# A change to a kernel

A Trainium2 kernel in raw Bass. Each change is traced through the code before it is run; then its result is given, and at the end why.

## The inputs

From the reference program:

~~~python
D_MODEL = 1024
BATCH = 1
SEQ = 256
DEPTH = 2
CHUNK = 64
Q_BLOCK = 128
ROPE_THETA = 10000.0
EPS = 1e-6
A_HEADS = 4
A_HEAD_DIM = 64
A_V_DIM = 2 * A_HEAD_DIM
B_HEADS = 8
B_KV_HEADS = 2
B_HEAD_DIM = 64
WINDOW = 128
WINDOW_CHUNKS = WINDOW // CHUNK
A_Q = A_HEADS * 2 * A_HEAD_DIM
A_K = A_HEADS * 2 * A_HEAD_DIM
A_V = A_HEADS * A_V_DIM
B_Q = B_HEADS * B_HEAD_DIM
B_K = B_KV_HEADS * B_HEAD_DIM
B_V = B_KV_HEADS * B_HEAD_DIM
L0_IN = A_Q + A_K + A_V + B_Q + B_K + B_V
L0_OUT = A_V + B_Q
L0_SPLIT = (A_Q, A_Q + A_K, A_Q + A_K + A_V, A_Q + A_K + A_V + B_Q,
            A_Q + A_K + A_V + B_Q + B_K)
C_HEADS = 16
C_Q_RANK = 256
C_KV_RANK = 128
C_NOPE = 64
C_ROPE = 32
C_V = 64
C_QK = C_NOPE + C_ROPE
C_IN = C_Q_RANK + C_KV_RANK + C_ROPE
C_OUT = C_HEADS * C_V
D_FF = 2816
N_EXPERTS = 8
TOP_K = 2
D_FF_EXPERT = 3584
kernel_name = "hybrid_diff_swa_mla_moe_trunk"
_drawn_inputs = setup_inputs
def setup_inputs(seed: int = 0) -> dict:
    key = jax.random.key(seed)
    ks = jax.random.split(key, 32)
    def w(k, shape, fan_in):
        return jax.random.normal(k, shape, jnp.float32) * fan_in ** -0.5
    def gain(k, n):
        return 1.0 + 0.05 * jax.random.normal(k, (n,), jnp.float32)
    return {
        "x": jax.random.normal(ks[0], (BATCH, SEQ, D_MODEL), jnp.float32),
        "l0_norm_attn": gain(ks[1], D_MODEL),
        "l0_w_in": w(ks[2], (D_MODEL, L0_IN), D_MODEL),
        "l0_a_q_norm": gain(ks[3], A_HEAD_DIM),
        "l0_a_k_norm": gain(ks[4], A_HEAD_DIM),
        "l0_a_lambda": 0.1 * jax.random.normal(ks[5], (4, A_HEAD_DIM), jnp.float32),
        "l0_a_subln": gain(ks[6], A_V_DIM),
        "l0_b_q_norm": gain(ks[7], B_HEAD_DIM),
        "l0_b_k_norm": gain(ks[8], B_HEAD_DIM),
        "l0_b_sinks": 0.5 * jax.random.normal(ks[9], (B_HEADS,), jnp.float32),
        "l0_w_out": w(ks[10], (L0_OUT, D_MODEL), L0_OUT),
        "l0_norm_ffn": gain(ks[11], D_MODEL),
        "l0_ffn_w_gu": w(ks[12], (D_MODEL, 2 * D_FF), D_MODEL),
        "l0_ffn_w_down": w(ks[13], (D_FF, D_MODEL), D_FF),
        "l1_norm_attn": gain(ks[14], D_MODEL),
        "l1_c_w_in": w(ks[15], (D_MODEL, C_IN), D_MODEL),
        "l1_c_q_lora_norm": gain(ks[16], C_Q_RANK),
        "l1_c_kv_lora_norm": gain(ks[17], C_KV_RANK),
        "l1_c_w_uq": w(ks[18], (C_Q_RANK, C_HEADS * C_QK), C_Q_RANK),
        "l1_c_w_ukv": w(ks[19], (C_KV_RANK, C_HEADS * (C_NOPE + C_V)), C_KV_RANK),
        "l1_c_q_norm": gain(ks[20], C_QK),
        "l1_c_k_norm": gain(ks[21], C_QK),
        "l1_c_w_out": w(ks[22], (C_OUT, D_MODEL), C_OUT),
        "l1_norm_ffn": gain(ks[23], D_MODEL),
        "l1_router": w(ks[24], (D_MODEL, N_EXPERTS), D_MODEL),
        "l1_exp_w_gu": w(ks[25], (N_EXPERTS, D_MODEL, 2 * D_FF_EXPERT), D_MODEL),
        "l1_exp_w_down": w(ks[26], (N_EXPERTS, D_FF_EXPERT, D_MODEL), D_FF_EXPERT),
    }
def setup_inputs(seed=0):
    import zlib
    import numpy as np
    out = dict(_drawn_inputs(seed))
    spreads = {}
    factors = {'l0_b_q_norm': 4.691,
     'l0_b_k_norm': 4.711,
     'l0_b_sinks': 8.0,
     'l1_c_q_lora_norm': 3.955,
     'l1_c_kv_lora_norm': 3.08,
     'l1_c_q_norm': 8.0,
     'l1_c_k_norm': 4.146}
    for name, (base, spread) in spreads.items():
        noise = np.random.default_rng([zlib.crc32(name.encode()), seed]).standard_normal(out[name].shape)
        drawn = base * np.exp(spread * noise) if base else spread * noise
        out[name] = __import__('jax').numpy.asarray(drawn.astype(out[name].dtype))
    for name, factor in factors.items():
        out[name] = (out[name] * factor).astype(out[name].dtype)
    return out
~~~

## The kernel

This version passes the check below. Parts that the changes do not touch are left out, as marked.

~~~python
import math
import numpy as np
import concourse.bass as bass
from concourse import mybir
from contextlib import ExitStack
P = 128
D = 1024
SEQ = 256
NT = SEQ // P
KC = D // P
CHUNK = 64
EPS = 1e-6
A_HEADS, A_MAPS, HD, A_VD = 4, 2, 64, 128
B_HEADS, B_KV = 8, 2
ZA_Q, ZA_K, ZA_V = 0, 512, 1024
ZB_Q, ZB_K, ZB_V = 1536, 2048, 2176
L0_IN = 2304
N_QK_A, N_QK_B = 16, 10
C_HEADS, C_NOPE, C_ROPE, C_V = 16, 64, 32, 64
C_QK = C_NOPE + C_ROPE
# ... lines 21 to 26 left out
COLS = 512
RING = 6
SLOTS = 3
PIECE = 2048
def dense_pieces(name, rows, cols, order=None):
    out = []
    for n in order or range(-(-cols // COLS)):
        w = min(COLS, cols - n * COLS)
        step = min(rows // P, PIECE // w)
# ... lines 36 to 44 stand in the diff
IN1 = dense_pieces("w_in1", D, C_IN)
UQ = dense_pieces("w_uq", C_QR, C_HEADS * C_QK)
UKV = [("w_ukv", 0, 0, 1, 2048)]
OUT1 = dense_pieces("w_out1", D, D)
# ... lines 49 to 54 left out
        for kind in ("ffn_g", "ffn_u"):
# ... lines 56 to 75 left out
NU = len(EXP)
# ... lines 77 to 105 left out
SPLIT_BLOCKS = len(BLOCK0) - 2
# ... lines 107 to 119 left out
    return max(i0 for i0 in GATHERS if i0 <= i)
# ... lines 121 to 128 left out
    return uses[-1] if uses else None
def scatters_before(p, i):
    if p == 0:
        return 4 * sum(at < i for at in SCATTER_AT) + (4 if i > NE else 0)
# ... lines 133 to 142 stand in the diff
LO_AHEAD = {"AB": {2: (0, 0), 3: (0, 1)}, "C": {4: (0, 0), 5: (0, 1)}}
LO_LATE = {"AB": ((1, 0), (1, 1)), "C": ((1, 0), (1, 1))}
U0 = len(STREAM)
SLAB_HOMES = 15
# ... lines 147 to 156 left out
PLACE_AT = [(FREE_HOME, 2), (14, 1), (RING_PAIRS[0], 2), (15, 2), (17, 1), (RING_PAIRS[1], 2)]
# ... lines 158 to 160 left out
assert sum(n for _, n in PLACE_AT) == HOMES + len(EARLY) + 1
# ... lines 162 to 169 left out
        for q, (_, n) in enumerate(PLACE_AT):
# ... lines 171 to 175 left out
TRANSFERS = transfers()
TRANSFER_OF = [j for j, (_, m0, m1) in enumerate(TRANSFERS) for _ in range(m0, m1)]
assert len(TRANSFER_OF) == NE * NU
def home_of(m):
    q, m0, _ = TRANSFERS[TRANSFER_OF[m]]
# ... lines 181 to 198 left out
X_NORM0, X_MERGE0, X_NORM1 = 0, 4, 8
# ... lines 200 to 208 left out
def piece_halves(u):
    name, _, c0, c1, w = STREAM[u]
# ... lines 211 to 225 left out
R_NORM0, R_QK0, R_SUB, R_NORM1, R_NORM2, R_LORA, R_KQ1, R_NORM3 = 0, 2, 10, 12, 14, 16, 18, 22
R_COLS = [1, 1] + [n for n in IN0_HEADS for _ in range(NT)] + [4, 4, 1, 1, 1, 1, 2, 2, 16, 16, 16, 16, 1, 1]
R_OFF = [sum(R_COLS[:i]) for i in range(len(R_COLS))]
def build(nc, A):
    f32, f32r, i32 = mybir.dt.float32, mybir.dt.float32r, mybir.dt.int32
    ALU, ACT, AX = mybir.AluOpType, mybir.ActivationFunctionType, mybir.AxisListType
    ctx = ExitStack()
    with ctx:
# ... lines 234 to 253 left out
        ident = sb("ident", [P, P])
        stat = sb("stat", [P, sum(R_COLS)])
# ... lines 256 to 311 left out
        qkT0 = arena2[:, 0:13 * SEQ].rearrange("p (s n) -> p s n", s=13)
# ... lines 313 to 332 left out
        sq = arena3[:, 0:1024]
# ... lines 334 to 353 left out
        tab0 = tabs[:, 0:1024].rearrange("p (k t c d) -> p k t c d", k=4, t=NT, c=2)
        tab1 = [o.rearrange("p (t c) -> p t c", t=NT) for o in (misc[:, 0:128], tabs[:, 0:128])]
        PS = ctx.enter_context(nc.psum_tensor("PS", [P, 8, COLS], f32))
        def bank(b):
            return PS[:, b, :]
# ... lines 359 to 372 left out
        used = sem("pieces_used")
# ... lines 374 to 378 left out
        squared = sem("squared")
# ... lines 380 to 392 left out
        evacuated = sem("evacuated")
        qk_normed = sem("qk_normed")
        qk_transposed = sem("qk_transposed")
        qkT_ready = sem("qkT_ready")
        scored = sem("scored")
        first_tile = sem("first_tile_done")
        qkT_copied = sem("qkT_copied")
# ... lines 400 to 458 left out
        def _(sp):
# ... lines 460 to 521 left out
            def main_pass():
                e, at = 0, 0
                freed = [None] * PLACES
                for q, m0, m1 in TRANSFERS:
                    k, count = PLACE_AT[q]
                    tables = k == SLAB_HOMES and freed[q] is None
# ... lines 528 to 573 left out
        def _(pool):
            steps = [0]
            def link(ins):
                steps[0] += 1
                ins.then_inc(pool_step, 1)
                pool.wait_ge(pool_step, steps[0])
# ... lines 580 to 617 left out
            for t in range(NT):
                pool.wait_ge(evacuated, 11 + t)
                pool.wait_ge(squared, 17 + t)
# ... lines 621 to 634 left out
            pool.wait_ge(qk_normed, 6)
# ... lines 636 to 640 left out
            pool.tensor_tensor(zt[:, :, C_NOPE:], zt[:, :, C_NOPE:], tmp, ALU.add).then_inc(last_rotated, 1)
# ... lines 642 to 648 left out
        def _(a):
            steps = [0]
            def link(ins):
                steps[0] += 1
                ins.then_inc(act_step, 1)
                a.wait_ge(act_step, steps[0])
            def split_part(u, k):
                if k == 0:
                    a.wait_ge(ring_loaded[u % RING], 16 * (u // RING + 1))
                    if u >= SLOTS:
                        a.wait_ge(used, u - SLOTS + 1)
                halves = piece_halves(u)
                for o0, o1, g in halves[k]:
                    hi, src = w_hi[:, u % SLOTS, o0:o1], ring[:, ring_slot(u), o0:o1]
# ... lines 663 to 670 left out
            def split_ahead(u):
                v = u + SLOTS
                if v < U0:
                    split_piece(v, piece_floats(STREAM[v]))
            def after(u, task=None):
                if task is not None:
                    a.wait_ge(used, u + 1)
                    task()
                split_ahead(u)
            def split_bank(i, dst, src):
                a.wait_ge(transposed, i + 1)
                a.activation(dst, src, ACT.Copy).then_inc(hi_split, 1)
# ... lines 683 to 686 left out
                for c in range(4 * g, 4 * g + 4):
                    ins = a.activation(hT_hi[:, c, t * P:(t + 1) * P], bank(b)[:, (c % 4) * P:(c % 4 + 1) * P], ACT.Copy,
                                       scale=gains[:, c:c + 1])
                ins.then_inc(hi_split, 1)
# ... lines 691 to 697 stand in the diff
                    a.wait_ge(bias_ready, s0 // 2 + i + 1)
                    if kind == "C" and i == 3:
                        a.wait_ge(last_rotated, 1)
                    elif kind == "C" and i == 5:
                        a.wait_ge(qk_transposed, 24)
                    elif i >= 2 and not (kind == "C" and i == 2):
                        a.wait_ge(probs_transposed, s0 + (4 if kind == "C" and i == 4 else 2 * i - 2))
                        if kind == "C" and i > 5:
                            a.wait_ge(probs_summed, i - 5)
                    sm = small[kind][:, i % (2 if kind == "AB" else 4), :]
                    for s in range(2):
# ... lines 709 to 711 left out
                        for m in range(2):
                            o, c = 2 * m + s, 4 * j + 2 * s + m
                            ins = a.activation(probs_of(kind, i)[:, s, m, :], scores_of(kind, i)[:, m, s, :], ACT.Exp,
                                               bias=sm[:, 4 + o:5 + o], scale=q_scale[:, 0, t, c:c + 1],
                                               accum_out=sm[:, 8 + o:9 + o] if kind == "AB" or t == 0 else None)
                        ins.then_inc(exp_done, 1)
                def copy_probs(j):
                    t, p = j // 8, j % 8
                    nb = (t + 1) * (1 if kind == "AB" and p < 4 else 2)
                    a.wait_ge(probs_transposed, s0 + j + 1)
                    if j >= 2:
                        a.wait_ge(pv_done, s0 + j - 1)
# ... lines 724 to 726 left out
                    if kind == "AB" and p == 5 and t == 0:
                        a.wait_ge(pv_done, s0 + 8 * t + 4)
# ... lines 729 to 732 left out
                        ins.then_inc(squared, 1)
# ... lines 734 to 736 left out
                def steps_of_heads():
# ... lines 738 to 754 left out
                    split_part(ahead[0] + SLOTS, 1)
# ... lines 756 to 758 left out
                    split_part(ahead[1] + SLOTS, 0)
                    split_part(ahead[1] + SLOTS, 1)
                    copies(7)
                exps(0)
# ... lines 763 to 769 stand in the diff
                        exps(j + 2)
                    if j in HI_AHEAD[kind]:
                        i, k = HI_AHEAD[kind][j]
                        split_part(ahead[i] + SLOTS, k)
# ... lines 774 to 779 left out
                if kind == "C":
                    split_ahead(ahead[2])
            a.dma_start(ident[:, :], A["ident"]).then_inc(ident_loaded, 16)
# ... lines 783 to 797 left out
            def evacuate(dst, b, scale):
                a.activation(dst, b, ACT.Copy, scale=scale).then_inc(evacuated, 1)
            for i, (_, n, c0, c1, w) in enumerate(IN0):
                def task():
                    q = IN0_ORDER.index(n)
                    for t in range(NT):
                        if q == 0:
                            a.wait_ge(rstd_ready, R_NORM0 + t + 1)
                        dst, src = z[:, t, n * COLS:n * COLS + w], bank((4 + 2 * q + t) % 8)[:, 0:w]
                        if n * COLS == ZB_Q:
                            dst = dst.rearrange("p (s m d) -> p m s d", s=4, m=2)
                            src = src.rearrange("p (m s d) -> p m s d", s=4, m=2)
                        evacuate(dst, src, stat[:, R_OFF[R_NORM0 + t]:R_OFF[R_NORM0 + t] + 1])
                    if q < 4:
                        a.wait_ge(evacuated, 2 * q + 2)
                        for t in range(NT):
# ... lines 814 to 827 stand in the diff
                        a.wait_ge(lam_exp, 1)
# ... lines 829 to 835 stand in the diff
                    split_ahead(i)
            def copy_heads(i, dst, b):
# ... lines 838 to 849 stand in the diff
            split_half(X_NORM1, 0, 0, 2)
            split_half(X_NORM1 + 1, 1, 0, 3)
            split_ahead(f0 - 2)
            split_half(X_NORM1 + 2, 0, 1, 2)
# ... lines 854 to 857 left out
            split_ahead(f0 - 1)
            for i, (name, k, c0, c1, w) in enumerate(FFN):
# ... lines 860 to 890 left out
            for t in range(NT):
                if t == 0:
                    a.wait_ge(first_tile, F_IN1)
                else:
                    a.wait_ge(used, first(IN1) + len(IN1))
# ... lines 896 to 900 left out
                a.wait_ge(evacuated, 11 + t)
                o = R_OFF[R_LORA + t]
                for c0, c1, acc in ((0, C_QR, stat[:, o:o + 1]), (C_QR, C_QR + C_KVR, stat[:, o + 1:o + 2]),
                                    (C_QR + C_KVR, C_IN, k_rope[:, t, 64:65])):
                    ins = a.activation(hflat[:, C_IN * t + c0:C_IN * t + c1], z1[:, t, c0:c1], ACT.Square,
                                       accum_out=acc)
                ins.then_inc(squared, 1)
                split_ahead(first(IN1) + t)
            for t in range(NT):
# ... lines 910 to 912 left out
                else:
                    a.wait_ge(used, first(UKV) + 1)
                kb = k1[:, t, :].rearrange("p (s n) -> p s n", n=C_QK)
                o = R_OFF[R_LORA + t]
                for n in range(4):
                    src = bank(4 * t + n).rearrange("p (s n) -> p s n", n=C_NOPE + C_V)
                    a.activation(kb[:, 4 * n:4 * n + 4, 0:C_NOPE], src[:, :, 0:C_NOPE], ACT.Copy,
                                 scale=stat[:, o + 1:o + 2]).then_inc(k_ready, 1)
# ... lines 921 to 923 left out
                a.activation(k_sq.rearrange("p (s n) -> p s n", n=C_NOPE), kb[:, :, 0:C_NOPE], ACT.Square)\
                    .then_inc(squared, 1)
                if t == 0:
                    split_ahead(first(UKV))
            def query_copies(t):
# ... lines 929 to 931 left out
                else:
                    a.wait_ge(used, first(UQ) + len(UQ))
                o = R_OFF[R_LORA + t]
                for n in range(3):
                    a.activation(q1[t][:, n * COLS:(n + 1) * COLS], bank(4 * t + n), ACT.Copy,
                                 scale=stat[:, o:o + 1]).then_inc(q_evac, 1)
            def query_squares(t):
# ... lines 939 to 941 left out
                a.activation(q_sq[t], q1[t].rearrange("p (b n) -> p b n", b=2), ACT.Square).then_inc(q_squared, 1)
            def last_values():
                vb = v1[:, 1, :].rearrange("p (s n) -> p s n", n=C_V)
                o = R_OFF[R_LORA + 1]
                for n in range(4):
                    src = bank(4 + n).rearrange("p (s n) -> p s n", n=C_NOPE + C_V)
# ... lines 948 to 950 left out
            def transposed_heads(t, q, groups):
                for g in groups:
                    src = bank(HEAD_BANKS[t, q][g])[0:C_QK, :].rearrange("p (s n) -> p s n", s=4)
                    a.wait_ge(qk_transposed, 8 + 8 * t + 4 * q + g + 1)
                    a.activation((kT1, qT1)[q][0:C_QK, 4 * g:4 * g + 4, t * P:(t + 1) * P], src, ACT.Copy,
                                 scale=gains[0:C_QK, G_QK:G_QK + 1] if q else 1.0).then_inc(qkT_ready, 1)
# ... lines 957 to 1085 left out
        def _(v):
            steps = [0]
            def link(ins):
                steps[0] += 1
                ins.then_inc(dve_step, 1)
                v.wait_ge(dve_step, steps[0])
            def split_part(u, k):
                halves = piece_halves(u)
                v.wait_ge(hi_ready, 2 * u + (k + 1 if len(halves) == 2 else 2))
                for o0, o1, g in halves[k]:
                    lo, src = w_lo[:, u % SLOTS, o0:o1], ring[:, ring_slot(u), o0:o1]
# ... lines 1097 to 1106 left out
            def split_ahead(u):
                w = u + SLOTS
                if w < U0:
                    split_piece(w, piece_floats(STREAM[w]))
# ... lines 1111 to 1132 left out
            def norm_mean(r, nsq, t):
                v.wait_ge(squared, nsq + t + 1)
                mean_square(r + t, 1.0 / D)
            def rotate(zt, nh, width, lead, half, cos, sin, between=None):
                s = zt.rearrange("p (s n) -> p s n", n=width)
                tmp = rope_tmp[:, 0:nh * 2 * half].rearrange("p (s n) -> p s n", n=2 * half)
                link(v.tensor_tensor(tmp[:, :, 0:half], s[:, :, lead + half:lead + 2 * half],
                                     bc(sin[:, 0:half], 1, nh), ALU.mult))
                link(v.tensor_tensor(tmp[:, :, half:2 * half], s[:, :, lead:lead + half],
                                     bc(sin[:, half:2 * half], 1, nh), ALU.mult))
                if between:
                    between()
                link(v.tensor_tensor(s[:, :, lead:], s[:, :, lead:], bc(cos, 1, nh), ALU.mult))
                return v.tensor_tensor(s[:, :, lead:], s[:, :, lead:], tmp, ALU.add)
            def query_scale(t, c0, r, nh, scale):
                s = stat[:, R_OFF[r]:R_OFF[r] + nh]
                link(v.tensor_scalar(q_scale[:, 0, t, c0:c0 + nh], s, scale, None, ALU.mult))
                link(v.tensor_scalar(q_scale[:, 1, t, c0:c0 + nh], s, -scale, None, ALU.mult))
            def attention(s0, kind, ahead, i0):
                def front(i):
# ... lines 1153 to 1157 left out
                    v.wait_ge(scored, s0 // 2 + i + 1)
                    ins = v.memset(sc[0:CHUNK, :, :, nk - CHUNK:nk], NEG)
                    if kind == "AB" and j >= 2:
# ... lines 1161 to 1167 left out
                        v.wait_ge(bias_ready, s0 // 2 + i + 1)
# ... lines 1169 to 1176 left out
                def back(i):
# ... lines 1178 to 1181 left out
                    v.wait_ge(exp_done, s0 + 2 * i + 2)
                    if kind == "C":
                        if t == 1:
                            v.tensor_reduce(fields[:, 2], probs_of(kind, i).rearrange("p s m n -> p m s n"),
                                            AX.X, ALU.add).then_inc(probs_summed, 1)
# ... lines 1187 to 1192 left out
                    else:
# ... lines 1194 to 1196 left out
                        for s in range(2):
                            p0, p1 = probs[:, i % 2, s, 0, 0:nk], probs[:, i % 2, s, 1, 0:nk]
                            v.scalar_tensor_tensor(out=p0, in0=p1, scalar=sm[:, 28 + s:29 + s], in1=p0,
                                                   op0=ALU.mult, op1=ALU.add).then_inc(probs_ready, 1)
# ... lines 1201 to 1204 left out
                def sub_mean(t):
                    v.wait_ge(squared, 11 + t)
                    v.wait_ge(sums_kept, 2 * t + 2)
                    sub = stat[:, R_OFF[R_SUB + t]:R_OFF[R_SUB + t] + A_HEADS]
                    v.scalar_tensor_tensor(out=sub, in0=sub, scalar=1.0 / A_VD, in1=rinv[:, t, 8:8 + A_HEADS],
                                           op0=ALU.mult, op1=ALU.add).then_inc(ms_ready, 1)
                def final(t, g):
                    v.wait_ge(pv_done, s0 + 8 * t + 4 * g + 4)
# ... lines 1213 to 1247 left out
                if kind == "C":
                    first_steps()
                else:
                    front(0)
# ... lines 1252 to 1257 stand in the diff
                        split_half(i0, 0, 0, 5)
                    if j in LO_AHEAD[kind]:
                        i, k = LO_AHEAD[kind][j]
                        split_part(ahead[i] + SLOTS, k)
                    if kind == "AB" and j + 2 < 8:
                        front(j + 2)
                    if kind == "AB" and j == 5:
                        split_half(i0, 0, 0, 5)
                    if kind == "AB" and j == 6:
                        v.wait_ge(pv_done, s0 + 12)
# ... lines 1268 to 1270 left out
                        v.tensor_reduce(stat[:, o:o + A_HEADS], h[:, 1, 512:1024].rearrange("p (s n) -> p s n", n=A_VD),
                                        AX.X, ALU.add).then_inc(squared, 1)
# ... lines 1273 to 1285 left out
            def add_residual(t, n, b):
                xs = x[:, t, n * COLS:(n + 1) * COLS]
                v.tensor_tensor(xs, xs, b, ALU.add).then_inc(x_updated, 1)
            def residual(pieces, k, between):
                u0 = first(pieces)
                v.wait_ge(early_out, 1 if pieces is OUT0 else 2)
# ... lines 1292 to 1297 left out
                v.wait_ge(used, u0 + len(pieces))
# ... lines 1299 to 1304 left out
                split_piece(u, piece_floats(STREAM[u]))
            gained_half(0, 1, 1)
            gained_half(1, 1, 3)
            split_ahead(0)
# ... lines 1309 to 1315 stand in the diff
                link(v.tensor_tensor(gains[:, G_QK:G_QK + 1], gains[:, G_QK:G_QK + 1], gains[:, G_QK + 1:G_QK + 2], ALU.mult))
                link(v.tensor_scalar(sinks[:, 1, :], sinks[:, 0, :], -1.0, None, ALU.mult))
                v.wait_ge(padded, 1)
                link(v.tensor_tensor(rw_gained[:, :, 0:NE], rw, bc(gains[:, G_MOE:G_MOE + KC], 2, NE), ALU.mult))
                v.wait_ge(tab_in, 16 * 2)
                link(v.tensor_tensor(rope_tmp[:, 0:HD], raw_lam[:, 0, :], raw_lam[:, 1, :], ALU.mult))
                link(v.tensor_tensor(rope_tmp[:, HD:2 * HD], raw_lam[:, 2, :], raw_lam[:, 3, :], ALU.mult))
                v.tensor_reduce(lam[:, 0:2], rope_tmp[:, 0:2 * HD].rearrange("p (k n) -> p k n", k=2), AX.X, ALU.add)\
                    .then_inc(lam_exp, 1)
                v.wait_ge(lam_exp, 1)
                v.wait_ge(tabs_built, 1)
            def chunk_heads(t, q):
                n = IN0_ORDER[q]
                return z[:, t, n * COLS:n * COLS + IN0_HEADS[q] * HD]
# ... lines 1330 to 1372 stand in the diff
            attention(0, "AB", range(len(IN0) - LATE, len(IN0)), X_MERGE0)
            f0 = first(FFN)
            def halves1():
                split_half(X_NORM1, 0, 0, 2)
                split_half(X_NORM1 + 1, 1, 0, 3)
            residual(OUT0, F_OUT0, halves1)
            split_ahead(f0 - 2)
# ... lines 1380 to 1384 left out
            def silu_gate(k, t, w):
                v.wait_ge(sig_ready, 2 * k + t + 1)
                v.scalar_tensor_tensor(out=act[:, t, 0:w], in0=sig[:, t, 0:w], scalar=1.0, in1=bank(t)[:, 0:w],
                                       op0=ALU.add, op1=ALU.mult).then_inc(silu_step, 1)
# ... lines 1389 to 1392 left out
            for i, (name, k, c0, c1, w) in enumerate(FFN):
# ... lines 1394 to 1400 left out
                def first_silus():
                    v.wait_ge(first_tile, F_UP)
                    silu_up(k, 0, w)
                    v.wait_ge(used, f0 + i + 1)
# ... lines 1405 to 1426 left out
            def add_ffn(t, n):
                if t + n < 2:
                    v.wait_ge(first_tile, F_FFN + 2 * t + n)
                else:
                    v.wait_ge(used, f0 + len(FFN))
# ... lines 1432 to 1445 left out
            for t in range(NT):
# ... lines 1447 to 1449 left out
                v.wait_ge(squared, 17 + t)
# ... lines 1451 to 1456 left out
            def key_sums(t):
                r = R_KQ1 + t
                s = stat[:, R_OFF[r]:R_OFF[r] + C_HEADS]
                v.wait_ge(squared, 19 + t)
                v.wait_ge(key_rotated, t + 1)
                link(v.tensor_reduce(s, k_sq.rearrange("p (s n) -> p s n", n=C_NOPE), AX.X, ALU.add))
                v.tensor_scalar(s, s, k_rope[:, t, 64:65], 1.0 / C_QK, ALU.add, ALU.mult).then_inc(ms_ready, 1)
            def key_heads(t):
# ... lines 1465 to 1469 left out
                v.tensor_tensor(kb[:, :, C_NOPE:], bc(k_rope[:, t, 0:C_ROPE], 1, C_HEADS), bc(s, 2, C_ROPE), ALU.mult)\
                    .then_inc(qk_normed, 1)
            def values(t):
                vb = v1[:, t, :].rearrange("p (s n) -> p s n", n=C_V)
                o = R_OFF[R_LORA + t]
                for n in range(4):
                    src = bank(4 * t + n).rearrange("p (s n) -> p s n", n=C_NOPE + C_V)
# ... lines 1477 to 1486 left out
            def query_heads(t, between):
# ... lines 1488 to 1490 left out
                return rotated.then_inc(qk_normed, 1)
            def transposed_heads(t, q, g):
                src = bank(HEAD_BANKS[t, q][g])[0:C_QK, :].rearrange("p (s n) -> p s n", s=4)
                dst = (kT1, qT1)[q][0:C_QK, 4 * g:4 * g + 4, t * P:(t + 1) * P]
# ... lines 1495 to 1724 left out
            with v.If(most > 0):
                for p in range(1, PASSES):
# ... lines 1727 to 1732 left out
                    else:
                        v.tensor_scalar(sorted_slot, sorted_slot, -float(CAP), None, ALU.add).then_inc(router_step, 1)
# ... lines 1735 to 1741 left out
        def _(pe):
# ... lines 1743 to 1746 left out
            def keep_clock(b, n):
                for _ in range(n):
                    pe.matmul(bank(b), hT_hi[:, 0, 0:P], hT_hi[:, 0:2, :].rearrange("p c n -> p (c n)"),
                              start=True, stop=True)
            def idle_clock(b, n, w=COLS):
                for _ in range(n):
                    pe.matmul(bank(b)[:, 0:w], idle[:, 0:P], idle[:, 0:w], start=True, stop=True)
            def transpose_half(src, t, g, b):
                for c in range(4):
                    cc = 4 * g + c
                    ins = pe.transpose(bank(b)[:, c * P:(c + 1) * P], src[:, t, cc * P:(cc + 1) * P], ident[:, :])
# ... lines 1758 to 1766 stand in the diff
                    ins.then_inc(used, 1)
            def piece_products(u, t, out):
                return chunk_products(u, t, out, STREAM[u][2], STREAM[u][3])
            def chunk_products(u, t, out, k0, k1):
                c0, w = STREAM[u][2], STREAM[u][4]
                s = u % SLOTS
                for c in range(k0, k1):
                    o = (c - c0) * w
# ... lines 1775 to 1778 left out
            def attention(s0, kind, pieces, i0, heads=None):
                m0, u0 = s0 // 4, first(pieces)
                def scores(i):
                    t = i // 4
                    nk = P * (t + 1)
                    if kind == "C" and i < 3:
                        pe.wait_ge(qkT_ready, 8 + i)
                    elif kind == "C" and i == 3:
                        pe.wait_ge(qkT_copied, 6)
                    elif kind == "C" and i < 6:
                        pe.wait_ge(qkT_ready, 9 + i)
# ... lines 1790 to 1795 stand in the diff
                            if kind == "AB":
                                r = slice(m * HD, (m + 1) * HD)
                                q = qkT0[r, p if p < 4 else 8 + p - 4, t * P:(t + 1) * P]
                                kk = qkT0[r, 4 + p if p < 4 else 12, 0:nk]
# ... lines 1800 to 1804 left out
                def transposes(i):
# ... lines 1806 to 1809 left out
                    else:
                        pe.wait_ge(exp_done, s0 + i + 1)
                    if i >= 2:
                        pe.wait_ge(probsT_ready, s0 + i - 1)
                    elif kind == "C":
                        pe.wait_ge(qkT_ready, 11 + i)
                    for m in range(maps):
                        for b in range(t + 1):
                            j = m * (t + 1) + b
                            ins = pe.transpose(bank(2 + i % 2)[:, j * P:(j + 1) * P],
                                               probs_of(kind, i // 2)[:, i % 2, m, b * P:(b + 1) * P], ident[:, :])
                    ins.then_inc(probs_transposed, 1)
# ... lines 1822 to 1827 stand in the diff
                        pe.wait_ge(merged, m0 + 1)
                    if i == 12 and kind == "AB":
                        pe.wait_ge(lo_split, i0 + 1)
                    maps = 1 if kind == "AB" and p < 4 else 2
                    for m in range(maps):
                        if kind == "AB" and p < 4:
                            out = bank(4)[:, p * P:(p + 1) * P]
                            col, w = ZA_V + p * A_VD, A_VD
                        elif kind == "AB":
# ... lines 1837 to 1854 left out
                def first_steps():
# ... lines 1856 to 1859 left out
                    pe.wait_ge(exp_done, s0 + 4)
# ... lines 1861 to 1867 left out
                    pe.wait_ge(exp_done, s0 + 8)
                    heads(1, 1, range(2, 4))
                    outputs(2)
                    step(3)
                    scores(5)
                    outputs(3)
                scores(0)
# ... lines 1875 to 1880 stand in the diff
                    if kind == "C":
                        step(i)
                    if i + 2 < 8:
                        scores(i + 2)
                    if kind == "AB":
                        step(i)
                    if i == 5:
                        pe.wait_ge(exp_done, s0 + 14)
                        transpose_half(h, 0, 1, 1)
                        for _ in range(FILL_LATE[kind]):
# ... lines 1891 to 1917 left out
            def bank0(n, t):
                return bank((4 + 2 * IN0_ORDER.index(n) + t) % 8)
            def ready0(i, n, c0, t):
                k = 2 * IN0_ORDER.index(n) + t
                if k < NT:
# ... lines 1923 to 1943 stand in the diff
                    transpose_half(x, t, 0, banks[t])
            def rest_of_out(pieces, i0, updated, banks):
                u0 = first(pieces)
                for i in range(2):
                    pe.wait_ge(lo_split, i0 + 3 + i)
                    piece_products(u0 + i, 1, bank(6)).then_inc(used, 1)
                piece_products(u0 + 2, 0, bank(1))
                piece_products(u0 + 2, 1, bank(7)).then_inc(used, 1)
                first_halves(updated, banks)
                piece_products(u0 + 3, 0, bank(1)).then_inc(first_tile, 1)
                piece_products(u0 + 3, 1, bank(7)).then_inc(used, 1)
# ... lines 1955 to 1965 left out
            for i, (name, k, c0, c1, w) in enumerate(FFN):
# ... lines 1967 to 2007 left out
                ins.then_inc(used, 1)
# ... lines 2009 to 2020 left out
            piece_products(u + 1, 0, bank(4)[:, 0:C_IN]).then_inc(first_tile, 1)
            pe.wait_ge(lo_split, X_NORM2 + 3)
            piece_products(u, 1, bank(5)[:, 0:C_IN]).then_inc(used, 1)
            def transpose_lora(t):
                pe.wait_ge(evacuated, 11 + t)
# ... lines 2026 to 2030 left out
            piece_products(u + 1, 1, bank(5)[:, 0:C_IN]).then_inc(used, 1)
            u = first(UKV)
            for t in range(NT):
# ... lines 2034 to 2044 left out
                ins.then_inc((first_tile, used)[t], 1)
            for t in range(NT):
                pe.wait_ge((v_copied, v_ready)[t], 1)
                for n in range(len(UQ)):
# ... lines 2049 to 2055 left out
                    if t:
                        ins.then_inc(used, 1)
                    elif n == len(UQ) - 1:
                        ins.then_inc(first_tile, 1)
            def transpose_heads1(t, q, groups=range(4)):
                src = q1[t] if q else k1[:, t, :]
# ... lines 2062 to 2154 left out
            def transpose_scatters():
                pe.wait_ge(onehot_ready, MARKS + NT)
                for b in range(6):
                    s0, s1 = BLOCK0[b], BLOCK0[b + 1]
                    for t in range(NT):
                        o = 256 * (b % 2) + P * t
                        src = packed[:, t, s0:s1] if b < SPLIT_BLOCKS else last_gated[:, t, :]
# ... lines 2162 to 2164 left out
                for b in range(SPLIT_BLOCKS):
                    s0, s1 = BLOCK0[b], BLOCK0[b + 1]
# ... lines 2167 to 2181 left out
            def expert(p, i, e, ng, last):
# ... lines 2183 to 2191 left out
                for n, (kind, k, c) in enumerate(EXP):
# ... lines 2193 to 2208 left out
                    if p == 0:
                        q, m0, _ = TRANSFERS[TRANSFER_OF[i * NU + n]]
# ... lines 2211 to 2300 left out
def dense_tiles(inputs):
    src = {"w_in0": "l0_w_in", "w_out0": "l0_w_out", "w_in1": "l1_c_w_in", "w_uq": "l1_c_w_uq", "w_ukv": "l1_c_w_ukv",
           "w_out1": "l1_c_w_out", "ffn_g": "l0_ffn_w_gu", "ffn_u": "l0_ffn_w_gu", "ffn_d": "l0_ffn_w_down"}
    tiles = np.zeros((U0, P, PIECE), np.float32)
    for u, piece in enumerate(STREAM):
        name, n, c0, c1, w = piece
# ... lines 2307 to 2336 left out
    for n, (kind, k, c) in enumerate(EXP):
# ... lines 2338 to 2376 left out
~~~

## The check

Each version is built for the chip and then run in the instruction-level simulator with its race detector on. The run must end, and the outputs must be finite and agree with the reference within bounds. A version can fail by a data race, a semaphore race, a deadlock, NaN or inf, wrong values, a read of memory that it has not written, or a refusal by the build. The simulator fills memory that was never written with NaN and refuses most reads of bytes that still belong to an earlier tile.

## Change 1, to the kernel above

~~~diff
--- before.py
+++ after.py
@@ -36,9 +36,9 @@
         for c in range(0, rows // P, step):
             out.append((name, n, c, c + step, w))
     return out
-IN0_ORDER = (3, 4, 0, 1, 2)
+IN0_ORDER = (0, 1, 3, 4, 2)
 LATE = SLOTS
-IN0_HEADS = (8, 2, 8, 8)
+IN0_HEADS = (8, 8, 8, 2)
 IN0 = dense_pieces("w_in0", D, L0_IN, IN0_ORDER)
 IN0 = [("w_in0", IN0_ORDER[0], c0, c1, COLS) for c0, c1 in ((0, 1), (1, 2), (2, 4), (4, 6), (6, 8))] + IN0[2:]
 OUT0 = dense_pieces("w_out0", D, D)
@@ -133,10 +133,11 @@
     return 4 * len(SCATTER_AT) + 4 + 4 * (NE + 1) * (p - 1) + 4 * i
 STREAM = IN0 + OUT0 + FFN + IN1 + UKV + UQ + OUT1
 FILL_LATE = {"AB": 3, "C": 0}
-FILL = {"AB": (9, 3, 3, 3, 7), "C": (0, 0, 0, 0, 1)}
+FILL = {"AB": (3, 3, 3, 3, 7), "C": (0, 0, 0, 0, 1)}
 SCAT_BANKS = (3, 4, 5, 7)
 ADD_BANKS = (3, 4, 5, 7)
 LAST_BANKS = (0, 1, 2, 6)
+SECOND_MAP = ((0, 2, 2, 0), (0, 3, 3, 0), (1, 3, 3, P), (1, 2, 4, 0))
 HEAD_BANKS = {(0, 0): (0, 1, 2, 3), (0, 1): (4, 5, 6, 7), (1, 0): (2, 3, 4, 5), (1, 1): (0, 1, 6, 7)}
 SLAB = 1152
 HI_AHEAD = {"AB": {}, "C": {}}
@@ -691,7 +692,7 @@
             def norm_square(r, t, out):
                 a.activation(out, x[:, t, :], ACT.Square,
                              accum_out=stat[:, R_OFF[r + t]:R_OFF[r + t] + 1]).then_inc(squared, 1)
-            def attention(s0, kind, ahead, i0):
+            def attention(s0, kind, ahead, i0, values_in=None):
                 def exps(i):
                     t, j = i // 4, i % 4
                     nk = P * (t + 1)
@@ -763,7 +764,9 @@
                 if kind == "C":
                     steps_of_heads()
                 else:
+                    values_in()
                     exps(1)
+                    split_ahead(len(IN0) - 1)
                 for j in range(8 if kind == "C" else 0, 8):
                     copies(j)
                     if j + 2 < 8:
@@ -814,14 +817,6 @@
                             if q:
                                 a.wait_ge(ms_ready, R_QK0 + 2 * (q - 1) + t + 1)
                             m = IN0_HEADS[q] * HD
-                            if q == 3:
-                                for k in range(IN0_HEADS[q]):
-                                    c, o = k * HD, R_OFF[R_QK0 + 2 * q + t] + k
-                                    ins = a.activation(sq[:, t * COLS + c:t * COLS + c + HD],
-                                                       z[:, t, n * COLS + c:n * COLS + c + HD], ACT.Square,
-                                                       accum_out=stat[:, o:o + 1])
-                                ins.then_inc(squared, 1)
-                                continue
                             a.activation(sq[:, t * COLS:t * COLS + m], z[:, t, n * COLS:n * COLS + m], ACT.Square)\
                                 .then_inc(squared, 1)
                     if q == 1:
@@ -829,7 +824,7 @@
                         a.activation(lam[:, 2:4], lam[:, 0:2], ACT.Exp).then_inc(lam_exp, 1)
                 if 1 < i < len(IN0) - LATE:
                     split_ahead(i)
-                if c1 == KC:
+                if c1 == KC and i < len(IN0) - 1:
                     a.wait_ge(used, i + 1)
                     task()
                 if len(IN0) - LATE <= i < len(IN0) - 1:
@@ -838,12 +833,14 @@
                 a.wait_ge(qk_transposed, i + 1)
                 a.activation(dst, b, ACT.Copy).then_inc(qkT_ready, 1)
             for t in range(NT):
-                for g in range(0, 4, 2):
-                    copy_heads(4 * t + g, qkT0[:, 4 * g:4 * g + 4, t * P:(t + 1) * P],
-                               bank(4 * t + g).rearrange("p (s n) -> p s n", s=4))
-            split_ahead(len(IN0) - 1)
+                for g in range(2):
+                    copy_heads(2 * t + g, qkT0[:, 4 * g:4 * g + 4, t * P:(t + 1) * P],
+                               bank(2 * t + g).rearrange("p (s n) -> p s n", s=4))
+            def last_values0():
+                a.wait_ge(used, len(IN0))
+                task()
             a.wait_ge(tabs_built, 1)
-            attention(0, "AB", range(len(IN0) - LATE, len(IN0)), X_MERGE0)
+            attention(0, "AB", range(len(IN0) - LATE, len(IN0)), X_MERGE0, last_values0)
             for i in range(len(OUT0) - 2):
                 after(first(OUT0) + i)
             f0 = first(FFN)
@@ -1252,6 +1249,8 @@
                     front(1)
                 for j in range(4 if kind == "C" else 0, 8):
                     back(j)
+                    if kind == "AB" and j == 0:
+                        second_map_heads()
                     if kind == "C" and j + 2 < 8:
                         front(j + 2)
                     if kind == "C" and j == 5:
@@ -1309,7 +1308,6 @@
             split_ahead(1)
             for t in range(NT):
                 norm_mean(R_NORM0, 0, t)
-            tables = (2, 3, 0, 1)
             def early_values():
                 v.wait_ge(early_loaded, 16)
                 link(v.tensor_scalar(gains[:, G_SUB:G_SUB + 1], gains[:, G_SUB:G_SUB + 1], 1.0 - LAM_INIT, None, ALU.mult))
@@ -1330,43 +1328,37 @@
             for i, (_, n, c0, c1, w) in enumerate(IN0):
                 def task():
                     q = IN0_ORDER.index(n)
-                    if q == 4:
-                        return
                     nh = IN0_HEADS[q]
                     if q == 0:
                         early_values()
                     for t in range(NT):
                         r = R_QK0 + 2 * q + t
                         v.wait_ge(squared, 3 + 2 * q + t)
-                        if q < 3:
-                            link(v.tensor_reduce(stat[:, R_OFF[r]:R_OFF[r] + nh],
-                                                 sq[:, t * COLS:t * COLS + nh * HD].rearrange("p (s n) -> p s n", n=HD),
-                                                 AX.X, ALU.add))
+                        link(v.tensor_reduce(stat[:, R_OFF[r]:R_OFF[r] + nh],
+                                             sq[:, t * COLS:t * COLS + nh * HD].rearrange("p (s n) -> p s n", n=HD),
+                                             AX.X, ALU.add))
                         mean_square(r, 1.0 / HD)
                     for t in range(NT):
                         r = R_QK0 + 2 * q + t
-                        link(rotate(chunk_heads(t, q), nh, HD, 0, HD // 2, tab0[:, tables[q], t, 0, :],
-                                    tab0[:, tables[q], t, 1, :]))
+                        link(rotate(chunk_heads(t, q), nh, HD, 0, HD // 2, tab0[:, q, t, 0, :], tab0[:, q, t, 1, :]))
                         v.wait_ge(rstd_ready, r + 1)
                         if q in (1, 3):
                             s = chunk_heads(t, q).rearrange("p (s n) -> p s n", n=HD)
                             v.tensor_tensor(s, s, bc(stat[:, R_OFF[r]:R_OFF[r] + nh], 2, HD), ALU.mult)\
                                 .then_inc(qk_normed, 1)
                         else:
-                            query_scale(t, 8 if q == 0 else 0, r, nh, HD ** -0.5)
+                            query_scale(t, 8 if q == 2 else 0, r, nh, HD ** -0.5)
                 if 1 < i < len(IN0) - LATE:
                     split_ahead(i)
-                if c1 == KC:
+                if c1 == KC and i < len(IN0) - 1:
                     v.wait_ge(used, i + 1)
                     task()
-            def copy_heads(i, dst, b):
-                v.wait_ge(qk_transposed, i + 1)
-                v.tensor_copy(dst, b).then_inc(qkT_copied, 1)
-            for t in range(NT):
-                for g in range(1, 4, 2):
+            def second_map_heads():
+                for k, (t, g, b, o) in enumerate(SECOND_MAP):
                     m = min(4, 13 - 4 * g)
-                    copy_heads(4 * t + g, qkT0[:, 4 * g:4 * g + m, t * P:(t + 1) * P],
-                               bank(4 * t + g)[:, 0:m * P].rearrange("p (s n) -> p s n", s=m))
+                    v.wait_ge(qk_transposed, (5, 7, 7, 8)[k])
+                    v.tensor_copy(qkT0[:, 4 * g:4 * g + m, t * P:(t + 1) * P],
+                                  bank(b)[:, o:o + m * P].rearrange("p (s n) -> p s n", s=m)).then_inc(qkT_copied, 1)
             v.wait_ge(lam_exp, 2)
             link(v.tensor_tensor(lam[:, 4:5], lam[:, 3:4], lam[:, 2:3], ALU.subtract))
             link(v.tensor_scalar(lam[:, 4:5], lam[:, 4:5], -LAM_INIT, None, ALU.add))
@@ -1758,9 +1750,9 @@
                 ins.then_inc(transposed, 1)
             def piece_wait(u, o):
                 pe.wait_ge(lo_ready, half_of(u, o))
-            def project(pieces, bank_of, ready):
+            def project(pieces, bank_of, ready, count=None):
                 u0 = first(pieces)
-                for i, (_, n, c0, c1, w) in enumerate(pieces):
+                for i, (_, n, c0, c1, w) in enumerate(pieces[:count]):
                     for t in range(NT):
                         ready(i, n, c0, t)
                         ins = piece_products(u0 + i, t, bank_of(n, t)[:, 0:w])
@@ -1790,6 +1782,10 @@
                         pe.wait_ge(qkT_copied, 5 + i)
                     elif i >= 2:
                         pe.wait_ge(exp_done, s0 + 2 * i - 2)
+                    if kind == "AB" and i in (0, 4):
+                        pe.wait_ge(qkT_ready, 2 + i // 2)
+                    elif kind == "AB" and i in (2, 6):
+                        pe.wait_ge(qkT_copied, 1 + i // 2)
                     for s in range(2):
                         p = 2 * (i % 4) + s
                         for m in range(2):
@@ -1822,6 +1818,9 @@
                 def values(i):
                     t, p = i // 8, i % 8
                     pe.wait_ge(probsT_ready, s0 + i + 1)
+                    if kind == "AB" and i == 0:
+                        pe.wait_ge(qkT_copied, 4)
+                        pe.wait_ge(evacuated, 10)
                     if kind == "C" and i == 0:
                         pe.wait_ge(qkT_copied, 8)
                     if i == 8:
@@ -1875,6 +1874,9 @@
                 scores(1)
                 if kind == "C":
                     first_steps()
+                else:
+                    heads()
+                    pe.wait_ge(qkT_copied, 3)
                 for i in range(4 if kind == "C" else 0, 8):
                     if i < len(FILL[kind]):
                         keep_clock(2, FILL[kind][i])
@@ -1923,21 +1925,28 @@
                     pe.wait_ge(lo_split, X_NORM0 + t + 1 + (2 if c0 >= KC // 2 else 0))
                 if k >= 8 and c0 == 0:
                     pe.wait_ge(evacuated, k - 7)
-            project(IN0, bank0, ready0)
-            pe.wait_ge(evacuated, 10)
+            def transpose_heads0(t, g, b, o):
+                for j in range(4 * g, min(4 * g + 4, 13)):
+                    c = j * P if j < 8 else ZB_Q + (j - 8) * P
+                    ins = pe.transpose(bank(b)[:, o + (j % 4) * P:o + (j % 4 + 1) * P], z[:, t, c:c + P], ident[:, :])
+                ins.then_inc(qk_transposed, 1)
+            def last_values0():
+                u = len(IN0) - 1
+                piece_products(u, 1, bank0(2, 1)).then_inc(used, 1)
+                pe.wait_ge(qk_normed, 4)
+                pe.wait_ge(qkT_ready, 4)
+                for t, g, b, o in SECOND_MAP:
+                    if b == 4:
+                        pe.wait_ge(evacuated, 9)
+                    transpose_heads0(t, g, b, o)
+            project(IN0, bank0, ready0, len(IN0) - 1)
+            pe.wait_ge(evacuated, 8)
             for t in range(NT):
-                pe.wait_ge(qk_normed, 3 + t)
-                for g in range(4):
-                    for j in range(4 * g, min(4 * g + 4, 13)):
-                        if j < 8:
-                            src = z[:, t, j * P:(j + 1) * P]
-                        else:
-                            src = z[:, t, ZB_Q + (j - 8) * P:ZB_Q + (j - 7) * P]
-                        ins = pe.transpose(bank(4 * t + g)[:, (j % 4) * P:(j % 4 + 1) * P], src, ident[:, :])
-                    ins.then_inc(qk_transposed, 1)
-            pe.wait_ge(qkT_ready, 4)
-            pe.wait_ge(qkT_copied, 4)
-            attention(0, "AB", OUT0, X_MERGE0)
+                pe.wait_ge(qk_normed, 1 + t)
+                for g in range(2):
+                    transpose_heads0(t, g, 2 * t + g, 0)
+            piece_products(len(IN0) - 1, 0, bank0(2, 0))
+            attention(0, "AB", OUT0, X_MERGE0, last_values0)
             def first_halves(updated, banks):
                 for t in range(NT):
                     pe.wait_ge(x_updated, updated + t)
~~~

### Trace

1. Hunks in order.
- `IN0_ORDER` becomes (0,1,3,4,2), `IN0_HEADS` (8,8,8,2): q=0,1 are A queries and keys, q=2,3 B queries and keys, q=4 A values.
- `FILL["AB"][0]` 9 to 3; new `SECOND_MAP`, banks 2, 3, 3, 4.
- ScalarE `attention` gains `values_in`, then `split_ahead(len(IN0) - 1)` after `exps(1)`.
- ScalarE: per-head `accum_out` squares removed; last task deferred; head copies from banks `2t+g`.
- VectorE: `second_map_heads()` after `back(0)`; `tables` removed; reduce for every q; `query_scale` offset 8 at q=2.
- TensorE: `project` gains `count`; new waits in `scores` and `values`; `heads()` and `qkT_copied >= 3` after `scores(1)`; transposes split into two groups; last piece split by t.

2. Projection banks. `bank0` is `(4+2q+t)%8`: q0 4,5; q1 6,7; q2 0,1; q3 2,3; q4 4,5. `ready0` waits `evacuated` k-7 only at `c0 == 0`, which the last piece (c0=4) does not have, so calling `piece_products` directly drops nothing there. The penultimate piece still waits 1 and 2. Whether `chunk_products` calls `piece_wait` is left out (1775 to 1778).

3. Indices. `R_COLS` follows `IN0_HEADS`; q=3 has n=4, chunk start 2048 = `ZB_K`, m=128, nh=2. `tab0[:, q]` matches the old map (old q0, B queries, used table 2; now q=2). The offset 8 follows B queries. The closure `task` in `last_values0` sees i, n=2, w=512 of the last trip, so q=4 and no squares. Consistent.

4. The removed branch's waits. `sq` reuse at q=3 is still behind `ms_ready >= R_QK0 + 2(q-1) + t + 1`, which comes after the q=2 reduce. VectorE waits `squared >= 3+2q+t`, up to 10; the count is unchanged and `sub_mean` still starts at 11.

5. First transposes, banks 0 to 3. Is q2/q3 data still being read there? `pe.wait_ge(evacuated, 8)` covers all eight evacuations through q3. `qk_normed` 1,2 now come from q=1, tiles 0,1, after the linked q=0 rotation. ScalarE copies wait `qk_transposed` 1 to 4 for bank `2t+g`, in matching order. Closed.

6. Second group. Entries increment `qk_transposed` to 5,6,7,8: (t0,g2) bank 2 columns 0:512; (t0,g3) j=12 bank 3 columns 0:128; (t1,g3) bank 3 columns 128:256; (t1,g2) bank 4. Banks 2,3 are free after `qkT_ready >= 4`. VectorE waits (5,7,7,8), so bank 3 is read only after both writes. Bank 4 is overwritten after `evacuated >= 9`, the t=0 values copy. `qk_normed >= 4` covers both tiles of z. m is 4,1,1,4. Ordered.

7. Cycle test. TensorE: last piece t0, `scores(0)`, `scores(1)`, last piece t1 (`used` = len(IN0)), then waits. ScalarE: `exps(0)`, wait `used`, evacuate 9 and 10, `exps(1)`. VectorE: `front(0)`, `front(1)`, `back(0)` (needs `exp_done` 2), copies, `front(2)`. `exps(0)` needs only `bias_ready` 1 from `front(0)`. TensorE's `qkT_copied >= 3` needs `back(0)` and `qk_transposed` 7, both issued earlier. The fourth copy needs `evacuated` 9, which needs `used`, already issued. No cycle in the printed lines.

8. Deferred split. `split_ahead(len(IN0)-1)` handles piece len(IN0)+2 and waits `used >= len(IN0)`, met. VectorE splits those pieces at `LO_AHEAD` j=2,3 and later, waiting `hi_ready`; ScalarE has issued it by then.

9. Scores operands. `scores(0)` waits `qkT_ready` 2 (tile 0, slots 0 to 7); `scores(1)` follows on the same sequencer. `scores(2)` waits `qkT_copied` 2 (slots 8 to 12, tile 0). `scores(4)` waits `qkT_ready` 4. `scores(6)` waits `qkT_copied` 4. All written before read.

10. Scores banks against pending head copies. `scores(0)` now runs after only `qkT_ready >= 2`, when banks 0,1 are read out but 2,3 may not be, and bank 4 holds an unevacuated result. `scores_of` is left out. From the printed AB uses, transposes take banks 2,3, values bank 4, `transpose_half(h, 0, 1, 1)` bank 1 after `exp_done >= 14`. That last wait indicates bank 1 holds scores of pair 6, so even pairs use bank 1 (with 0). The odd pair's banks are not printed; `split_half(i0, 0, 0, 5)` reads a merge transpose from bank 5, leaving 6,7. Banks 6,7 were evacuated at 3,4, within `evacuated >= 8`. No conflict is shown, but it rests partly on unseen lines.

11. The elif chain in `scores`. For AB, `elif i >= 2` waits `exp_done`; the new `if` is separate and keeps it.

12. `keep_clock(2, …)` writes bank 2 after `qkT_copied >= 3`, which covers the bank 2 copy (1) and both bank 3 copies (2,3). `transposes(0)` and `transposes(1)` into banks 2,3 follow that wait. `values(0)` writes bank 4 after `qkT_copied >= 4` and reads z values after `evacuated >= 10`, which also frees bank 5 for later values or merge use. `keep_clock` reads `hT_hi`, as does the last piece; reads only.

13. Bank 4 between engines. TensorE writes the t0 result, ScalarE reads after `used` (incremented by the later t1 matmul; the Trainium skill, "TensorE: Matmul & The Clock Gate", states matmuls finish in program order). Bank 5 is written by then too. Scores of B values into bank 4 or 5 cannot start before `values(0)`.

14. `hT_hi` reuse. The merge split writes `hT_hi` at j=4, long after `used` = len(IN0), which ScalarE waited on; VectorE inherits it through `exp_done`.

15. Aliasing. `qkT0` lies in `arena2`, `sq` in `arena3`; the homes of `probs`, `z` and `h` are left out. Newly overlapping in time: `exps(0)` writing probs while the last piece reads `hT_hi` and `w_hi`, and while the second group reads z. `qkT0` is now written before the last piece has run. If any of those share bytes, a race follows; the printed lines show none. ScalarE's `exps(0)` follows VectorE's q=3 task through `bias_ready`, so `sq` and `rope_tmp` are finished.

16. VectorE neighbours. `back(0)` writes SBUF `probs`, then come PSUM-source copies to `qkT0`, then `front(2)` memsets the score bank after `scored`. Different bytes. The q=2 `query_scale` writes are linked. Semaphore totals stay: `qk_transposed` 8, `qkT_ready` 4, `qkT_copied` 4, `evacuated` 10, so the C constants hold. Each has one incrementing engine in this phase.

17. Weighing. No fault follows from the printed lines. The riskiest new access is TensorE's transpose into bank 4 over the values result, closed by `pe.wait_ge(evacuated, 9)`, and its later reuse, closed by `pe.wait_ge(qkT_copied, 4)`. Remaining risk is an unseen score bank or alias (steps 10, 15), which would show as a data race. The forecast is a pass.

Verdict before the run: it passes the check (chance of passing: 66 in 100).

### Result

The version passed the check. It also gave the right result on a Trainium2 chip.

## Why change 1 passed

A near version failed with a data race:

~~~text
PsumBankConflict: PSUM bank conflict (core 0): DVE READ(PS) and the earlier PE WRITE(PS) both use PSUM bank 3, partitions 0-31, and nothing orders them: the earlier instruction is PE instruction #292 and engine DVE is only synchronized with PE instructions through #291.
Prior Instruction I-7979 :  PE Matmult out=[dt.float32@PS_set+1664:[[4096, 128], [1, 128]]] in=[dt.float32@ident_set:[[128, 128], [1, 128]], dt.float32@arena_set+5664:[[17696, 128], [1, 128]]] start_tensor_calc=True stop_tensor_calc=True is_transpose=True tile_size=(128, 128) tile_position=(0, 0)  update:S[qk_transposed]++1
[cut]
~~~

From that version to this one:

~~~diff
--- before.py
+++ after.py
@@ -1357,5 +1357,5 @@
                 for k, (t, g, b, o) in enumerate(SECOND_MAP):
                     m = min(4, 13 - 4 * g)
-                    v.wait_ge(qk_transposed, 5 + k)
+                    v.wait_ge(qk_transposed, (5, 7, 7, 8)[k])
                     v.tensor_copy(qkT0[:, 4 * g:4 * g + m, t * P:(t + 1) * P],
                                   bank(b)[:, o:o + m * P].rearrange("p (s n) -> p s n", s=m)).then_inc(qkT_copied, 1)
~~~

The tightest place is bank 3, which `SECOND_MAP` fills twice: `(0, 3, 3, 0)` writes columns 0:128 and raises `qk_transposed` to 6, and `(1, 3, 3, P)` writes columns 128:256 and raises it to 7. VectorE's copy for k=1 needs only columns 0:128, yet `v.wait_ge(qk_transposed, (5, 7, 7, 8)[k])` holds it until 7, when both writes are done.

The rule comes from the Trainium skill, "PSUM — Partial Sum Buffer": two engines on one bank and quadrant at once collide even on disjoint columns, so the guard goes by bank, not by address.

The near version had `5 + k`, so k=1 waited for 6 only. Its message names a DVE read and a PE write in bank 3 and agrees with that rule. The write, `I-7979`, sits at `PS_set+1664`, which is 3 × 512 + 128. Its source, `arena_set+5664`, is 128 wide, and it carries `qk_transposed`++: the entry `(1, 3, 3, P)`. DVE was synchronized through #291, one short of #292. The read is cut from the message; it is the k=1 copy: of the two copies out of bank 3, k=2 waits for 7 in both versions, and k=1 has the only wait that differs (5, 6, 7, 8 against 5, 7, 7, 8). The near version on a chip: not run.

The trace in hindsight. Step 6 decided it: "bank 3 is read only after both writes". It did not state the bank rule, and step 17 ranked bank 4 as riskiest.

Step 6's "`qk_normed >= 4` covers both tiles of z" is false as worded: it covers the query and key chunks, not the A values of either tile, written at `evacuated` 9 and 10; the second group does not read those.

Steps 2, 7, 10, 14 and 15 rested on left-out lines; step 10 guessed the score banks. Step 8 did so in part: `LO_AHEAD` and `LO_LATE` name `ahead[0]` and `ahead[1]` only, and VectorE's split of the deferred piece, `ahead[2] + SLOTS`, is not printed. The pass shows no race from score banks or aliases in the checker, and the chip result was right.

To carry over. When a change packs two TensorE results into different columns of one PSUM bank and quadrant, check that another engine's read of the first waits for the last write into that bank, not only for the write of its own columns, or that TensorE waits for that read before it writes the other columns.
